# A change to a kernel

A Trainium2 kernel in raw Bass. Each change is traced through the code before it is run; then its result is given, and at the end why.

## The inputs

From the reference program:

~~~python
D_MODEL = 1024
BATCH = 1
SEQ = 512
DEPTH = 1
MIX_WIDTH = D_MODEL
ATTN_WIDTH = D_MODEL // 2
GDN_WIDTH = MIX_WIDTH - ATTN_WIDTH
DIFF_HEAD_DIM = 128
DIFF_QK_DIM = DIFF_HEAD_DIM // 2
DIFF_HEADS = ATTN_WIDTH // DIFF_HEAD_DIM
ATTN_BLOCK = 128
GDN_HEAD_DIM = 128
GDN_HEADS = GDN_WIDTH // GDN_HEAD_DIM
CONV_WIDTH = 4
GDN_CHUNK = 64
IN_COLS = 3 * ATTN_WIDTH + 4 * GDN_WIDTH + 2 * GDN_HEADS
N_KEYS = 128
N_EXPERTS = N_KEYS * N_KEYS
PEER_HEADS = 8
PEER_TOPK = 16
PEER_KEY_DIM = 256
PEER_HALF = PEER_KEY_DIM // 2
PEER_BLOCK = 128
MOD_CHUNKS = 6
NORM_EPS = 1e-6
NEG_INF = -1e30
kernel_name = "hymba_diffattn_gdn_peer_layer"
_drawn_inputs = setup_inputs
def setup_inputs(seed: int = 0) -> dict:
    key = jax.random.key(seed)
    ks = jax.random.split(key, 24)
    D = D_MODEL
    def nrm(k, shape, scale):
        return jax.random.normal(k, shape, jnp.float32) * scale
    dt = jnp.exp(jax.random.uniform(ks[10], (DEPTH, GDN_HEADS), jnp.float32,
                                    minval=math.log(1e-3), maxval=math.log(1e-1)))
    return {
        "x": nrm(ks[0], (BATCH, SEQ, D), 1.0),
        "c": nrm(ks[1], (BATCH, D), 1.0),
        "w_mod": nrm(ks[2], (DEPTH, D, MOD_CHUNKS * D), 0.5 * D ** -0.5),
        "b_mod": nrm(ks[3], (DEPTH, MOD_CHUNKS * D), 0.01),
        "pre_mix_gain": 1.0 + nrm(ks[4], (DEPTH, D), 0.02),
        "post_mix_gain": 1.0 + nrm(ks[5], (DEPTH, D), 0.02),
        "pre_ffn_gain": 1.0 + nrm(ks[6], (DEPTH, D), 0.02),
        "post_ffn_gain": 1.0 + nrm(ks[7], (DEPTH, D), 0.02),
        "w_in": nrm(ks[8], (DEPTH, D, IN_COLS), D ** -0.5),
        "conv_w": nrm(ks[9], (DEPTH, CONV_WIDTH, 3 * GDN_WIDTH), CONV_WIDTH ** -0.5),
        "a_log": jnp.log(jax.random.uniform(ks[11], (DEPTH, GDN_HEADS), jnp.float32,
                                             minval=1.0, maxval=16.0)),
        "dt_bias": dt + jnp.log(-jnp.expm1(-dt)),
        "lambda_q1": nrm(ks[12], (DEPTH, DIFF_QK_DIM), 0.1),
        "lambda_k1": nrm(ks[13], (DEPTH, DIFF_QK_DIM), 0.1),
        "lambda_q2": nrm(ks[14], (DEPTH, DIFF_QK_DIM), 0.1),
        "lambda_k2": nrm(ks[15], (DEPTH, DIFF_QK_DIM), 0.1),
        "attn_norm_gain": 1.0 + nrm(ks[16], (DEPTH, DIFF_HEAD_DIM), 0.02),
        "gdn_norm_gain": 1.0 + nrm(ks[17], (DEPTH, GDN_HEAD_DIM), 0.02),
        "w_out": nrm(ks[18], (DEPTH, MIX_WIDTH, D), MIX_WIDTH ** -0.5),
        "w_query": nrm(ks[19], (DEPTH, D, PEER_HEADS * PEER_KEY_DIM), D ** -0.5),
        "sub_keys": nrm(ks[20], (DEPTH, PEER_HEADS, 2, N_KEYS, PEER_HALF), PEER_HALF ** -0.5),
        "expert_down": nrm(ks[21], (DEPTH, N_EXPERTS, D), D ** -0.5),
        "expert_up": nrm(ks[22], (DEPTH, N_EXPERTS, D), D ** -0.5),
    }
def setup_inputs(seed=0):
    import zlib
    import numpy as np
    out = dict(_drawn_inputs(seed))
    spreads = {}
    factors = {'post_ffn_gain': 8.0, 'lambda_q2': 4.591, 'gdn_norm_gain': 3.018}
    for name, (base, spread) in spreads.items():
        noise = np.random.default_rng([zlib.crc32(name.encode()), seed]).standard_normal(out[name].shape)
        drawn = base * np.exp(spread * noise) if base else spread * noise
        out[name] = __import__('jax').numpy.asarray(drawn.astype(out[name].dtype))
    for name, factor in factors.items():
        out[name] = (out[name] * factor).astype(out[name].dtype)
    return out
~~~

## The kernel

This version passes the check below. Parts that the changes do not touch are left out, as marked.

~~~python
import math
from contextlib import ExitStack
import concourse.bass as bass
from concourse import mybir
F32 = mybir.dt.float32
F32R = mybir.dt.float32r
BF16 = mybir.dt.bfloat16
I32 = mybir.dt.int32
U32 = mybir.dt.uint32
ALU = mybir.AluOpType
ACT = mybir.ActivationFunctionType
AX_X = mybir.AxisListType.X
P = 128
D = 1024
SEQ = 512
KD = D // P
NB = SEQ // P
H = 4
# ... lines 19 to 34 left out
T_DOWN = 52
T_UP = T_DOWN + N_TILES
T_ALL = T_UP + N_TILES
RAW = 4
SPLIT = 2
AHEAD = RAW + 2
# ... lines 41 to 58 left out
GDN_ORDER = (4, 5, 6, 7, 0, 1, 2, 3, 8, 9, 10, 11)
# ... lines 60 to 65 left out
def build(nc, x, c, mod_tiles, mod_bias_col, gain_cols, in_tiles,
# ... lines 67 to 72 left out
    with ExitStack() as ctx:
# ... lines 74 to 76 left out
        def at(name, shape, dt, offset=None):
# ... lines 78 to 80 left out
            offset = cursor[0] if offset is None else offset
# ... lines 82 to 96 left out
        whi = at("whi", [P, SPLIT, D], F32R)
        wlo = at("wlo", [P, SPLIT, D], F32R)
# ... lines 99 to 106 left out
        l2r = at("l2r", [P, 8, SEQ], F32, phase)
        modr = at("modr", [P, 8, D], F32)
        cursor[0] -= 4 * D * 4
        onat = at("onat", [P, NB, D], F32, cursor[0] - 4 * D * 4)
        xs2 = at("xs2", [P, NB, D], F32, cursor[0] - 4 * D * 4)
        kq = cursor[0]
        kaT = at("kaT", [P, H, SEQ], F32)
        qaT = at("qaT", [P, H, SEQ], F32)
        osq = at("osq", [P, NB * D], F32, kq)
        va_at = cursor[0]
        va = at("va", [P, NB, 512], F32)
        zs = at("zs", [P, NB, 512], F32)
        k_at = cursor[0] + 4 * SEQ * 4
        qkvT = at("qkvT", [P, 12, SEQ], F32)
        u = at("u", [P, NB, 512], F32, cursor[0] - 4 * SEQ * 4)
        t_base = cursor[0]
        Tm = at("Tm", [P, NB, 512], F32)
        TT = at("TT", [P, NB, 512], F32)
        PM = at("PM", [P, NB, 512], F32)
        after_t = cursor[0]
        diag = at("diag", [P, NB, P], F32, t_base)
        bias = at("bias", [P, 2, 512], F32, t_base)
        pr = at("pr", [P, 2, 2, 512], F32)
        pT = at("pT", [P, 2, 512], F32)
        rel = at("rel", [P, 512], F32)
        negm = at("negm", [P, 512], F32)
        wk = at("wk", [P, 4, 512], F32, t_base + 2 * 512 * 4)
        vbeta = at("vbeta", [P, NB, 512], F32, after_t)
        c_row = at("c_row", [P, D], F32, after_t + D * 4)
        masks = at("masks", [P, 10, P], F32)
        state = at("state", [P, 512], F32)
        vnew = at("vnew", [P, 512], F32)
        ones = at("ones", [P, P], F32, cursor[0] - 512 * 4)
        mrow = at("mrow", [P, 576], F32, cursor[0] + 3 * P * 4)
        gsm = at("gsm", [P, 288], F32)
        baw = at("baw", [P, KD, 8], F32)
        modcol = at("modcol", [P, 6, KD], F32)
        gcol = at("gcol", [P, 2, KD], F32)
        baT = at("baT", [8, SEQ], F32, kq + 2 * H * SEQ * 4 - SEQ * 4)
        baw_hi = at("baw_hi", [P, KD, 8], F32R, after_t + 2048)
        baw_lo = at("baw_lo", [P, KD, 8], F32R)
        xij = at("xij", [P, 2, P], I32, after_t)
        whi_x = at("whi_x", [P, 2, D // 2], F32R, k_at - 4 * SEQ * 4)
        wlo_x = at("wlo_x", [P, 2, D // 2], F32R)
        whi_y = at("whi_y", [P, 2, D // 2], F32R, k_at + 4 * SEQ * 4)
        wlo_y = at("wlo_y", [P, 2, D // 2], F32R)
        LT = at("LT", [P, NB, 512], F32, acts)
        LM = at("LM", [P, NB, 512], F32)
        QKT = at("QKT", [P, NB, 512], F32)
        wT = at("wT", [P, NB, 512], F32)
        egT = at("egT", [P, NB, 512], F32, cursor[0] - NB * 512 * 4)
        carried = vbeta[:, 0, :]
        E = vbeta
        v_copy = {10: state, 11: vnew}
        def out_weights(n):
            if n % 4 >= 2:
                return ((whi_x, wlo_x), (whi_y, wlo_y))[n % 4 - 2]
            return (whi[:, n % SPLIT, :].rearrange("p (a n) -> p a n", a=2),
                    wlo[:, n % SPLIT, :].rearrange("p (a n) -> p a n", a=2))
        def o_hi(k):
            return act_hi[:, k, :] if k < 4 else act_lo[:, k - 4, :]
        def o_lo(k):
            return act_hi[:, k + 4, :] if k < 4 else act_lo[:, k, :]
        M_NOT_AFTER, M_NOT_U, M_U, M_FIRST, MT = 0, 1, 2, 3, 4
        def mask4(m):
            return masks[:, m, :].unsqueeze(1).to_broadcast([P, H, P])
        def by_head(ap):
            return ap.rearrange("p (h n) -> p h n", h=H)
        conv_w = mrow[:, 0:48].rearrange("p (n j) -> p n j", n=12)
        hgain = mrow[:, 48:50]
        lam_in = mrow[:, 304:560]
        lam = mrow[:, 560:564]
        eps_t = small[:, 0:1]
        ssq = small[:, 4:8]
        rstd = small[:, 8:12]
        ssq2 = small[:, 32:40]
        asm = small[:, 40:52].rearrange("p (s v) -> p s v", s=2)
        rx = small[:, 56:60]
        G_BETA, G_Y, G_AY, G_SP, G_LNB, G_A, G_DEC, G_BEXP, G_LOG = range(9)
        G_C, G_B = G_Y, G_AY
        QK_STEPS = (6, 7, 8, 9)
        VK_STEPS = (13, 15, 17, 19)
        V_STEPS = (6, 7, 8, 12)
# ... lines 190 to 196 stand in the diff
        def g16(i):
            return gsm[:, 16 * i:16 * i + 16]
        g_last = gsm[:, 144:160]
        sums = gsm[:, 216:264]
        cum, cum_last, k_sums, q_sums = (gsm[:, 216 + 16 * i:232 + 16 * i] for i in range(4))
        o_ms = gsm[:, 176:208]
        def heads(g0):
            return o_ms.rearrange("p (b g) -> p b g", b=NB)[:, :, g0:g0 + 4]
        alog4 = gsm[:, 208:212]
        dt4 = gsm[:, 212:216]
        bank = [ctx.enter_context(nc.psum_tensor(f"bank{i}", [P, 512], F32)) for i in range(8)]
        cursor[0] = phase
        S = at("S", [P, NB, 2 * PH, P], F32)
        keys = at("keys", [P, 2 * PH, P], F32)
        qTs = at("qTs", [P, 2, SEQ], F32)
        hfl2 = at("hfl2", [P, 4, SEQ], F32)
        modf = at("modf", [P, 8, D], F32, phase + 32 * 1024)
        zeros = at("zeros", [P, NB * SEQ], F32, kq)
        cursor[0] = phase + 64 * 1024
        whi4 = at("whi4", [P, WSLOT, D], F32R)
        wlo4 = at("wlo4", [P, WSLOT, D], F32R)
        late = cursor[0]
        aout = at("aout", [P, 2, SEQ], F32)
        cand = at("cand", [P, PH, 256], F32)
        match = at("match", [P, PH, TOPK, TOPK], BF16)
        topf = at("topf", [P, 2 * PH, TOPK], BF16)
        best = at("best", [P, PH, TOPK], F32)
        pos = at("pos", [P, P], U32)
        posi = at("posi", [P, P], U32)
        posf = at("posf", [P, P], BF16)
        pick = at("pick", [P, 3, P], F32)
        gsum = at("gsum", [P, 2 * PH], F32)
        esp = at("esp", [P, P], F32)
        first_u = at("first_u", [P, P], U32)
        first_f = at("first_f", [P, P], F32)
        cell = at("cell", [P, P], F32)
        spare = at("spare", [P, P], F32)
        idx_cell = at("idx_cell", [P, NG, P], U32)
        merged = at("merged", [P, NG, P], F32)
        top = at("top", [P, NB, 2 * PH, TOPK], F32)
        topi = at("topi", [P, NB, 2 * PH, TOPK], U32)
        assert cursor[0] <= 228704
        cursor[0] = phase
        a_in = at("a_in", [P, RAW, TD], F32)
        g_in = at("g_in", [P, RAW, TD], F32)
        coef = at("coef", [P, WSLOT, TD], F32)
        chi = at("chi", [P, WSLOT, TD], F32R)
        clo = at("clo", [P, WSLOT, TD], F32R)
        idx_row = at("idx_row", [P, P], U32)
        idx_act = at("idx_act", [P, P], U32)
        gsp = at("gsp", [P, P], F32)
        asp = at("asp", [P, P], F32)
        assert cursor[0] <= phase + 32 * 1024
        rows = at("rows", [P, ROWS, D], F32, phase + 32 * 1024)
        ysq = at("ysq", [P, NB, D], F32, phase + 32 * 1024)
        x1 = at("x1", [P, NB, D], F32, late)
        yo = at("yo", [P, NB, D], F32)
        ysp = at("ysp", [P, D], F32)
        csp = at("csp", [P, P], F32)
        tokcol = small[:, 60:64]
        s_raw = [sem(f"raw_landed{i}") for i in range(RAW)]
        s_hi = sem("split_hi_ready")
        s_lo = sem("split_lo_ready")
        s_used = sem("split_used")
        s_x = [sem(f"x_landed{b}") for b in range(NB)]
        s_crow = sem("c_landed")
        s_cb = sem("c_broadcast")
        s_dg = sem("inverse_root_diagonals")
        s_c = sem("consts_landed")
        s_hc = sem("head_consts_landed")
        s_modl = [sem(f"mod_then_act_landed{i}") for i in range(4)]
        s_modl += [sem(f"mod_then_gates_landed{i}") for i in range(4)]
        s_modu = sem("mod_used")
        s_pool = sem("pool_consts")
        s_xij = sem("masks_made")
        s_cc = sem("c_silu")
        s_cols = sem("mod_columns_read")
        s_ssq = sem("sum_of_squares")
        s_msq = sem("mean_square")
        s_rt = sem("root")
# ... lines 277 to 296 left out
        s_sq = sem("qk_squares")
        s_l2 = sem("q_norm_sums")
# ... lines 299 to 305 left out
        s_mx = sem("attn_max")
# ... lines 307 to 310 left out
        s_av = sem("attn_values")
        s_oa = sem("attn_out_copied")
# ... lines 313 to 385 left out
        def mod_slot(m):
            if m < 16:
                t = modr[:, m % 8, :]
            elif m < 40:
# ... lines 390 to 397 left out
        def _(sp):
# ... lines 399 to 453 left out
            def down_tiles(t0, count):
                with sp.Fori(0, count // 4) as i:
                    for j in range(4):
# ... lines 457 to 460 left out
                        slot = (T_DOWN + AHEAD + j) % RAW
                        dq(raw[:, slot, :], expert_tiles[t + AHEAD]).then_inc(s_raw[slot], 16)
# ... lines 463 to 479 left out
            def up_tile(t, j, raw_more, gates_more):
                slot = (T_UP + AHEAD + j) % RAW
                if raw_more:
                    sp.wait_ge(s_lo, t + (T_UP + AHEAD - RAW + 1))
                    dq(raw[:, slot, :], expert_tiles[t + (N_TILES + AHEAD)]).then_inc(s_raw[slot], 16)
# ... lines 485 to 497 left out
            for b in FINISH:
                for half in range(2):
# ... lines 500 to 504 left out
                    elif half == 0:
# ... lines 506 to 508 left out
        def _(pool):
            g = nc.gpsimd
            g.memset(ident[:], 0.0)
            g.memset(ones[:], 1.0)
# ... lines 513 to 526 left out
            def lo(n, j):
                pool.wait_ge(s_hi, n + 1)
                g.tensor_tensor(wlo[:, j % SPLIT, :], raw[:, j % RAW, :],
                                whi[:, j % SPLIT, :].bitcast(F32), ALU.subtract).then_inc(s_lo, 1)
# ... lines 531 to 614 left out
        def _(act):
            sc = nc.scalar
            def hi(n):
# ... lines 618 to 624 left out
                elif n >= SPLIT:
                    act.wait_ge(s_used, n - SPLIT + 1)
                sc.copy(whi[:, n % SPLIT, :], raw[:, n % RAW, :]).then_inc(s_hi, 1)
# ... lines 628 to 719 left out
            def exps(i):
                act.wait_ge(s_mx, i + 1)
# ... lines 722 to 733 left out
            for s in range(T_OUT - SLOT0):
# ... lines 735 to 738 left out
                if s == H * NB:
                    act.wait_ge(s_used, T_OUT - 1)
                    sc.copy(v_copy[10][:], bank[T_OUT % 2][:]).then_inc(s_vc, 1)
                    act.wait_ge(s_oa, SUMS_AT + 1)
                    sc.activation(k_sums, k_sums, ACT.Ln, bias=eps_t).then_inc(s_l2r, 1)
                    act.wait_ge(s_l2, 1)
                    sc.activation(q_sums, bank[2][:, 0:16], ACT.Ln, bias=eps_t).then_inc(s_l2r, 1)
# ... lines 746 to 749 left out
                if s in (10, 14):
                    g = (s - 10) // 4
                    c0 = GDN_ORDER[4 * g]
                    act.wait_ge(s_conv, 4 * g + 4)
                    sc.activation(qkvT[:, c0:c0 + 4, :], qkvT[:, c0:c0 + 4, :],
# ... lines 755 to 757 left out
                if s in (11, 14):
                    g = (s - 11) // 3
                    c0 = GDN_ORDER[4 * g]
                    act.wait_ge(s_silu, g + 1)
                    for n in range(c0, c0 + 4):
                        sc.activation(l2r[:, n, :], qkvT[:, n, :], ACT.Square).then_inc(s_sq, 1)
# ... lines 764 to 913 left out
                act.wait_ge(s_used, T_QUERY + n + 1)
                if n >= 2:
                    act.wait_ge(s_qs, n - 1)
                sc.copy(qTs[:, n % 2, :], bank[n % 4][:]).then_inc(s_qT, 1)
                if n == 0:
                    act.wait_ge(s_x1o, 16 * NB)
                else:
                    scores_copied(n - 1)
                if n >= 2:
                    hi(T_QUERY + n + 2)
            scores_copied(15)
            def hi_of_down(i, j, t0):
                n = T_DOWN + 3 + t0 + j
                act.wait_ge(s_raw[n % RAW], i * 16 + 16 * (n // RAW + 1))
                sc.copy(whi4[:, n % WSLOT, :], raw[:, n % RAW, :]).then_inc(s_hi, 1)
            def gelu_of(i, j, t0, guarded=True):
                act.wait_ge(s_used, i * 4 + (T_DOWN + t0 + j + 1))
                if guarded:
                    act.wait_ge(s_ast[j % 2], i * 32 + 16 * ((t0 + j) // 2))
                sc.activation(aout[:, j % 2, :], bank[DOWN_BANK[j]][:], ACT.Gelu).then_inc(s_act, 1)
            def down_tiles(t0, count):
                with act.Fori(0, count // 4) as i:
                    for j in range(4):
                        hi_of_down(i, j, t0)
                        gelu_of(i, j, t0)
            def picked_exp(b):
                act.wait_ge(s_best, b + 1)
                sc.activation(pick[:, 2, :], best[:].rearrange("p h k -> p (h k)"),
                              ACT.Exp).then_inc(s_gexp, 1)
            hi(T_DOWN + 2)
            for j in range(4):
                hi_of_down(0, j, 0)
                gelu_of(0, j, 0, j >= 2)
                if j == BEST[0] - 2:
                    picked_exp(0)
            at_tile = 4
            for b in range(1, NB):
                down_tiles(at_tile, BEST[b] - 1 - at_tile)
                at_tile = BEST[b] - 1
                picked_exp(b)
            down_tiles(at_tile, GATE_TILE - at_tile)
            gate_copy(1)
            down_tiles(GATE_TILE, N_TILES - 4 - GATE_TILE)
            def round_coef(t, j):
                act.wait_ge(s_cf, t + 1)
                sc.copy(chi[:, j % WSLOT, :], coef[:, j % WSLOT, :]).then_inc(s_chi, 1)
            for j in range(4):
                hi_of_down(0, j, N_TILES - 4)
                gelu_of(0, j, N_TILES - 4)
                if j >= 1:
                    round_coef(j - 1, j - 1)
            def up_ahead(t, i, j, more):
                if more:
                    act.wait_ge(s_used, t + T_UP)
                    round_coef(t + 3, j + 3)
                    n = T_UP + 3 + j
                    act.wait_ge(s_raw[n % RAW], i * 16 + 16 * (n // RAW + 1))
                    sc.copy(whi4[:, n % WSLOT, :], raw[:, n % RAW, :]).then_inc(s_hi, 1)
            with act.Fori(0, N_TILES // 4 - 1) as i:
                for j in range(4):
                    up_ahead(i * 4 + j, i, j, True)
            up_ahead(N_TILES - 4, N_TILES // 4 - 1, 0, True)
            def out_square(b, half):
                w = slice(half * 512, (half + 1) * 512)
                return sc.activation(ysq[:, b, w], ysp[:, w] if b == NG else bank[2 * b + half][:],
                                     ACT.Square, accum_out=ssq2[:, 2 * b + half:2 * b + half + 1])
            for n, b in enumerate(FINISH):
                for half in range(2):
                    if b < NG:
                        act.wait_ge(s_yb, NB - 1 + 2 * b + half + 1)
                    elif half == 0:
                        act.wait_ge(s_axpy, PICKS)
                    last = out_square(b, half)
                    if half == 0:
                        last.then_inc(s_ysq, 1)
                last.then_inc(s_yq, 1)
                act.wait_ge(s_ym, NB + n + 1)
                sc.activation(rstd[:, b:b + 1], rstd[:, b:b + 1], ACT.Sqrt).then_inc(s_yr, 1)
        @block.tensor
        def _(pe):
# ... lines 994 to 1003 stand in the diff
                    mm(out_bank[:], whi[:, slot, w], act_hi[:, k, :], start=(k == 0), stop=False)
                    mm(out_bank[:], whi[:, slot, w], act_lo[:, k, :], start=False, stop=False)
                    last = mm(out_bank[:], wlo[:, slot, w], act_hi[:, k, :], start=False,
                              stop=(k == KD - 1))
                last.then_inc(s_used, 1)
            def natural_tile(slot, q, banks):
                for b in range(NB):
                    for kk in range(2):
                        k = 2 * q + kk
                        w = slice(kk * 512, (kk + 1) * 512)
                        a = slice(b * P, (b + 1) * P)
                        mm(banks[b][:], act_hi[:, k, a], whi[:, slot, w], start=(k == 0), stop=False)
                        mm(banks[b][:], act_hi[:, k, a], wlo[:, slot, w], start=False, stop=False)
                        last = mm(banks[b][:], act_lo[:, k, a], whi[:, slot, w], start=False,
                                  stop=(k == KD - 1))
                last.then_inc(s_used, 1)
            pe.wait_ge(s_pool, 1)
            pe.wait_ge(s_crow, 16)
            for half in range(2):
                last = mm(bank[half][:], ones[0:1, :], c_row[0:1, half * 512:(half + 1) * 512],
                          start=True, stop=True)
            last.then_inc(s_cb, 1)
            for _ in range(WARM):
                mm(bank[2][:, 0:P], ident[:], ident[:], start=True, stop=True)
            pe.wait_ge(s_cc, 1)
            pe.wait_ge(s_dg, 1)
            for k in range(KD):
                for b in range(NB):
                    last = mm(bank[k][:, b * P:(b + 1) * P], xn[:, b, k * P:(k + 1) * P], diag[:, b, :],
                              start=True, stop=True)
                last.then_inc(s_xT, 1)
            def natural_by_block(q):
                for kk in range(2):
                    k = 2 * q + kk
                    pe.wait_ge(s_hlo, k + 1)
                    w = slice(kk * 512, (kk + 1) * 512)
                    for b in range(NB):
                        a = slice(b * P, (b + 1) * P)
                        mm(bank[b][:], act_hi[:, k, a], whi[:, 0, w], start=(k == 0), stop=False)
                        mm(bank[b][:], act_hi[:, k, a], wlo[:, 0, w], start=False, stop=False)
                        last = mm(bank[b][:], act_lo[:, k, a], whi[:, 0, w], start=False, stop=False)
                last.then_inc(s_used, 1)
            for n in range(T_KQ):
                split_wait(n)
                if n < 2:
                    pe.wait_ge(s_xcp, (3, KD - 1)[n])
                if n in (0, 2):
                    natural_by_block(n // 2)
                else:
                    pe.wait_ge(s_hlo, n // 2 * 2 + 2)
                    natural_tile(n % SPLIT, n // 2, bank[4:8] if n % 2 else bank[0:4])
            pe.wait_ge(s_nat, NB)
            pe.wait_ge(s_bas, 2)
            for k in range(KD):
                mm(bank[2][0:8, :], baw_hi[:, k, :], act_hi[:, k, :], start=(k == 0), stop=False)
                mm(bank[2][0:8, :], baw_hi[:, k, :], act_lo[:, k, :], start=False, stop=False)
                last = mm(bank[2][0:8, :], baw_lo[:, k, :], act_hi[:, k, :], start=False,
                          stop=(k == KD - 1))
            last.then_inc(s_baT, 1)
            for n in range(T_KQ, SLOT0):
                split_wait(n)
                column_tile(n % SPLIT, bank[n % 2])
            pe.wait_ge(s_bac, 1)
            for b in range(NB):
                last = nc.tensor.transpose(bank[3][:, b * 8:b * 8 + 8], baT[:, b * P:(b + 1) * P],
                                           ident[0:8, 0:8])
            last.then_inc(s_ba, 1)
            def scores(i):
                h, b = divmod(i, NB)
                if i == 0:
                    pe.wait_ge(s_lam, 2)
                if i == 1:
                    pe.wait_ge(s_nat, 2 * NB)
                if b == 0:
                    pe.wait_ge(s_kq, 2 * h + 2)
                if i >= 2:
                    pe.wait_ge(s_mx, i - 1)
                for m in range(2):
                    r = slice(m * QK, (m + 1) * QK)
                    last = mm(bank[2 + 2 * (i % 2) + m][:, 0:(b + 1) * P], qaT[r, h, b * P:(b + 1) * P],
                              kaT[r, h, 0:(b + 1) * P], start=True, stop=True)
                last.then_inc(s_sc, 1)
            def transposes(i):
                pe.wait_ge(s_pd, i + 1)
                if i >= 1:
                    pe.wait_ge(s_ptc, i)
                for j in range(i % NB + 1):
                    last = nc.tensor.transpose(bank[6][:, j * P:(j + 1) * P],
                                               pr[:, i % 2, 0, j * P:(j + 1) * P], ident[:])
                last.then_inc(s_pt, 1)
            def values(i):
                h, b = divmod(i, NB)
                pe.wait_ge(s_ptc, i + 1)
# ... lines 1097 to 1117 stand in the diff
                return slice(h * HD, (h + 1) * HD)
            def rows_of(column, t, to):
                for h in range(H):
                    last = mm(to[:, hs(h)], g16(column)[:, 4 * t + h:4 * t + h + 1].to_broadcast([P, P]),
                              ident[:], start=True, stop=True)
                last.then_inc(s_row, 1)
            def grams(t0):
                for t in (t0, t0 + 1):
                    if t == 1:
                        pe.wait_ge(s_vc, 1)
                    if t >= 2:
                        pe.wait_ge(s_du[0], t - 1)
                    for h in range(H):
                        last = mm(bank[GRAM_BANK[t]][:, hs(h)], qkvT[:, 4 + h, blk(t)], qkvT[:, 4 + h, blk(t)],
                                  start=True, stop=True)
                    last.then_inc(s_kg, 1)
            for s in range(T_OUT - SLOT0):
                n = SLOT0 + s
                split_wait(n)
                if n - 2 < T_GDN:
                    pe.wait_ge(s_kq, n - 2 - T_KQ + 1)
                else:
                    pe.wait_ge(s_conv, n - 2 - T_GDN + 1)
                if n == T_OUT - 1:
                    pe.wait_ge(s_gcol2, 1)
                    pe.wait_ge(s_mx, H * NB)
                    for t in range(NB):
                        if t == NB - 1:
                            pe.wait_ge(s_l2r, 2)
# ... lines 1147 to 1160 stand in the diff
                    values(s - 2)
            def first_transposes(t):
                pe.wait_ge(s_t0, t + 1)
                for h in range(H):
                    last = nc.tensor.transpose(bank[T1_BANK[t]][:, hs(h)], TT[:, t, hs(h)], ident[:])
                last.then_inc(s_t1, 1)
            def c_rows(t):
                if t == 0:
                    pe.wait_ge(s_gcol2, 2)
                    pe.wait_ge(s_oa, H * NB)
                elif t >= 2:
                    pe.wait_ge(s_ce, t - 1)
                rows_of(G_C, t, bank[7 - t % 2])
            first_transposes(0)
            first_transposes(1)
            c_rows(0)
            def qk_products(t):
                if t < 2:
                    pe.wait_ge(s_ce, 3 + t)
                else:
                    pe.wait_ge(s_vtd, t - 1)
                for h in range(H):
                    last = mm(bank[7 - t % 2][:, hs(h)], qkvT[:, 4 + h, blk(t)], qkvT[:, h, blk(t)],
                              start=True, stop=True)
                last.then_inc(s_kg, 1)
            def vk_transposes(t):
                if t == 0:
                    pe.wait_ge(s_silu, 3)
                pe.wait_ge(s_vtd, NB + t)
                for h in range(H):
                    nc.tensor.transpose(bank[6][:, hs(h)], qkvT[:, 8 + h, blk(t)], ident[:])
                for h in range(H):
                    last = nc.tensor.transpose(bank[7][:, hs(h)], qkvT[:, 4 + h, blk(t)], ident[:])
                last.then_inc(s_vt, 1)
            def level_p(n):
                t = n % NB
                pe.wait_ge(s_lm, n + 1)
                if n < NB:
                    pe.wait_ge(s_td, n + 1)
                    if n == 1:
                        pe.wait_ge(s_vc, 2)
                else:
                    pe.wait_ge(s_tm, n - NB + 1)
                if n >= 2:
                    pe.wait_ge(s_pc, n - 1)
                for h in range(H):
                    last = mm(bank[t % 2][:, hs(h)], LM[:, t, hs(h)], Tm[:, t, hs(h)], start=True, stop=True)
                last.then_inc(s_pp, 1)
            def level_t(n):
                k, t = divmod(n, NB)
                pe.wait_ge(s_pc, n + 1)
                if n < NB:
                    pe.wait_ge(s_td, min(n + 2, NB))
                else:
                    pe.wait_ge(s_tc, n - NB + 1)
                if n >= 2:
                    pe.wait_ge(s_tm, n - 1)
                for h in range(H):
                    last = mm(bank[2 + t % 2][:, hs(h)], TT[:, t, hs(h)], PM[:, t, hs(h)],
                              start=True, stop=True)
                last.then_inc(s_tt, 1)
            def t_transposes(n):
                t = n % NB
                pe.wait_ge(s_tm, n + 1)
                if n == 0:
                    pe.wait_ge(s_td, NB)
                if n >= 2:
                    pe.wait_ge(s_tc, n - 1)
                for h in range(H):
                    last = nc.tensor.transpose(bank[4 + t % 2][:, hs(h)], Tm[:, t, hs(h)], ident[:])
                last.then_inc(s_tr, 1)
            def join_p(t):
                n = 5 * NB + t
                pe.wait_ge(s_tm, 4 * NB + t + 1)
                pe.wait_ge(s_pc, n - 1)
                for h in range(H):
                    last = mm(bank[t % 2][CJ:P, h * CJ:(h + 1) * CJ], LT[:, t, h * HD + CJ:(h + 1) * HD],
                              Tm[:, t, h * HD:h * HD + CJ], start=True, stop=True)
                last.then_inc(s_pp, 1)
            def join_t(t):
# ... lines 1241 to 1250 left out
            for n in range(6 * NB + 1):
                if n < 5 * NB:
                    level_p(n)
                elif n < 6 * NB:
# ... lines 1255 to 1257 left out
                elif n > 5 * NB:
# ... lines 1259 to 1401 left out
            for n in range(2, 17):
                if n < 16:
# ... lines 1404 to 1406 left out
                    column_tile(n % SPLIT, bank[n % 4])
                for m in range(2) if n == 2 else (n - 1,):
                    key_scores(m)
            def down_tile(i, j, free):
# ... lines 1411 to 1414 left out
                column_tile(j, bank[DOWN_BANK[j]], None, whi4, wlo4)
# ... lines 1416 to 1463 left out
        def _(dve):
# ... lines 1465 to 1514 left out
            def weight_low(n):
                dve.wait_ge(s_hi, n + 1)
                tt(wlo[:, n % SPLIT, :], raw[:, n % RAW, :], whi[:, n % SPLIT, :].bitcast(F32),
# ... lines 1518 to 1606 left out
            def biased(i):
# ... lines 1608 to 1621 left out
                last.then_inc(s_mx, 1)
# ... lines 1623 to 1633 left out
            def attn_out(i):
                h, b = divmod(i, NB)
                dve.wait_ge(s_av, i + 1)
                if i == SUMS_AT:
# ... lines 1638 to 1647 left out
            def q_column():
                dve.wait_ge(s_l2r, 2)
                stt(out=g16(G_C), in0=q_sums, scalar=-0.5, in1=cum, op0=ALU.mult, op1=ALU.add)
# ... lines 1651 to 1871 left out
            def top16(lists, between):
# ... lines 1873 to 1885 left out
                splits(between[0])
                v.drain()
                places(lists[:half], first)
                splits(between[1])
                places(lists[half:], first)
                splits(between[2])
                v.drain()
                struck(lists[:half])
                splits(between[3])
                struck(lists[half:])
                splits(between[4])
                v.drain()
                maxima(lists, second)
                splits(between[5])
                v.drain()
                places(lists[:half], second)
                splits(between[6])
                places(lists[half:], second)
                splits(between[7])
# ... lines 1905 to 2138 left out
~~~

## The check

Each version is built for the chip and then run in the instruction-level simulator with its race detector on. The run must end, and the outputs must be finite and agree with the reference within bounds. A version can fail by a data race, a semaphore race, a deadlock, NaN or inf, wrong values, a read of memory that it has not written, or a refusal by the build. The simulator fills memory that was never written with NaN and refuses most reads of bytes that still belong to an earlier tile.

## Change 1, to the kernel above

~~~diff
--- before.py
+++ after.py
@@ -190,7 +190,7 @@
         CONV_STEPS = {10: (3, 4, 5), 11: (9, 10, 11)}
         CROW_STEPS = (1, 4, 5)
         CEXP_STEPS = (2, 3, 5, 6)
-        SUMS_AT = 10
+        SUMS_AT = 11
         ROW_BANK = (3, 4, 5, 2)
         GRAM_BANK = (6, 0, 3, 4)
         T1_BANK = (5, 2, 3, 4)
@@ -994,10 +994,10 @@
             mm = nc.tensor.matmul
             def split_wait(n):
                 pe.wait_ge(s_lo, n + 1)
-            def column_tile(slot, out_bank, h_low=None, whi=whi, wlo=wlo, between=None):
+            def column_tile(slot, out_bank, h_low=None, whi=whi, wlo=wlo, between=None, at=(2, 4)):
                 for k in range(KD):
-                    if between is not None and k in (2, 4):
-                        between(k - 2)
+                    if between is not None and k in at:
+                        between(k - at[0])
                     if h_low is not None:
                         pe.wait_ge(s_hlo, h_low + k + 1)
                     w = slice(k * P, (k + 1) * P)
@@ -1097,21 +1097,28 @@
                 if i >= 1:
                     pe.wait_ge(s_oa, i)
                 if i == SUMS_AT:
-                    pe.wait_ge(s_sq, 4)
                     mm(bank[7][:, P:P + 16], masks[:, M_U, :], g16(G_LOG), start=True, stop=True)
                     mm(bank[7][:, P + 16:P + 32], ones[:], g16(G_LOG), start=True, stop=True)
-                    norm_sums(4, bank[7], P + 32)
                 for j in range(b + 1):
                     last = mm(bank[7][:, 0:HD], pT[:, i % 2, j * P:(j + 1) * P],
                               va[:, j, h * HD:(h + 1) * HD], start=(j == 0), stop=(j == b))
                 last.then_inc(s_av, 1)
-            def norm_sums(c0, to, w0):
-                for t in range(NB):
-                    for h in range(H):
-                        w = w0 + 4 * t + h
-                        last = mm(to[:, w:w + 1], l2r[:, c0 + h, t * P:(t + 1) * P], ones[:, 0:1],
-                                  start=True, stop=True)
+            def norm_sums(c0, to, w0, t):
+                if t == 0:
+                    pe.wait_ge(s_sq, 4 if c0 else 8)
+                for h in range(H):
+                    w = w0 + 4 * t + h
+                    last = mm(to[:, w:w + 1], l2r[:, c0 + h, t * P:(t + 1) * P], ones[:, 0:1],
+                              start=True, stop=True)
                 return last
+            def k_sums_between(k):
+                norm_sums(4, bank[7], P + 32, k // 2)
+            def q_sums_between(k):
+                if k == 0:
+                    pe.wait_ge(s_mx, H * NB - 1)
+                last = norm_sums(0, bank[2], 0, k // 2)
+                if k == 6:
+                    last.then_inc(s_l2, 1)
             def blk(t):
                 return slice(t * P, (t + 1) * P)
             def hs(h):
@@ -1147,14 +1154,14 @@
                         rows_of(G_B, t, bank[ROW_BANK[t]])
                     values(s - 2)
                     column_tile(n % SPLIT, bank[n % 2], between=grams)
+                elif s == SUMS_AT + 2:
+                    column_tile(n % SPLIT, bank[n % 2], between=k_sums_between, at=(1, 3, 5, 7))
+                elif s == H * NB:
+                    column_tile(n % SPLIT, bank[n % 2], between=q_sums_between, at=(1, 3, 5, 7))
                 else:
                     column_tile(n % SPLIT, bank[n % 2])
                 if s < H * NB:
                     scores(s)
-                if s == H * NB:
-                    pe.wait_ge(s_sq, 8)
-                    pe.wait_ge(s_mx, H * NB - 1)
-                    norm_sums(0, bank[2], 0).then_inc(s_l2, 1)
                 if 1 <= s <= H * NB:
                     transposes(s - 1)
                 if 2 <= s <= H * NB:
~~~

### Trace

1. The diff in order.
 - `SUMS_AT` goes from 10 to 11. It is used in `values` (PE), in `attn_out` (DVE), in ACT's `act.wait_ge(s_oa, SUMS_AT + 1)` and in PE's new `elif s == SUMS_AT + 2`.
 - `column_tile` gains `at=(2, 4)`, the values of k at which `between` is called, with `k - at[0]` as argument.
 - `values` loses `pe.wait_ge(s_sq, 4)` and `norm_sums(4, bank[7], P + 32)`.
 - `norm_sums` now does one block t, with `s_sq` waited at t == 0. `k_sums_between` writes bank 7 and `q_sums_between` writes bank 2, waiting on `s_mx` and raising `s_l2`.
 - In the slot loop, s == 13 and s == 16 pass these hooks, and the old q block after `column_tile` goes.

2. Hook arguments. With `at=(1, 3, 5, 7)`, k - 1 gives 0, 2, 4, 6, so `k // 2` gives t = 0, 1, 2, 3. KD is 8, so k reaches 7. The default `(2, 4)` gives `grams` 0 and 2, the same as `between(k - 2)`. `column_tile(j, bank[DOWN_BANK[j]], None, whi4, wlo4)` still binds by position. The local name `at` hides the allocator only inside `column_tile`, which allocates nothing. This hunk is sound.

3. Loop constants. `natural_tile(n % SPLIT, n // 2, ...)` over four q's gives T_KQ = 8. Eight k/q tiles (`2 * h + 2` for H = 4) suggest T_GDN = 16, and twelve tiles of qkvT suggest T_OUT = 28. `values(s - 2)` must reach i = 15, so s reaches 17 and SLOT0 is 10. Step 13 is n = 23, step 16 is n = 26, and step 17 is n = 27 = T_OUT - 1. The `n == T_OUT - 1` branch does not swallow either new branch.

4. Are all k sums in bank 7 before DVE reads them? Step 13 runs `column_tile` with the hook, then `scores(13)`, `transposes(12)` and `values(11)`. `values(11)` writes the cum columns and increments `s_av` to 12. MATMULs complete in program order, as the Trainium skill's tensor engine page states, so an increment on the last one covers the earlier sums. `attn_out(11)` waits `s_av >= 12`. The producer side of the read is ordered.

5. Do the later start flags spoil the sums? The cum matmuls and `values(11)` clear the written-bits of bank 7 by `start=True`. They clear bits and not data, and every sum is a single finished start/stop matmul. Its value stays until it is read.

6. Who still uses bank 7 when the k hook begins? `values(10)` ran at the end of step 12, writing `bank[7][:, 0:HD]` and raising `s_av` to 11. `attn_out(10)` then waits `dve.wait_ge(s_av, i + 1)` = 11 and takes that result from bank 7; its body is left out, but its increment is `s_oa`, which `values` uses as the bank's release: `if i >= 1: pe.wait_ge(s_oa, i)`. For bank 7 to be free of `attn_out(10)`, PE needs `s_oa >= 11`.

7. In the old code the k sums stood below that wait inside `values(SUMS_AT)`, so they inherited the release of the previous readout (`s_oa >= 10` for i = 10). Now they stand in step 13's `column_tile`, and `s_oa >= 11` comes only in `values(11)`, later in the same step. The last `s_oa` wait that PE has passed is 10, from `values(10)`, which covers `attn_out(9)` only.

8. Does another PE wait between `values(10)` and the hook order it? The waits are these.
 - `split_wait(23)`: `s_lo >= 24`. The slot comes free once tile 21 of step 11 is used, so the data dependence does not need `values(10)`.
 - `n - 2 = 21` is not below T_GDN, so `s_conv >= 6`, the release of tile 21, which PE produced in step 11, before `values(10)`.
 - `norm_sums` at t == 0: `s_sq >= 4`, the four ACT squares issued in ACT's step 11 after `s_silu >= 1`.
 None counts the readout of `values(10)`. The order of the conv and `attn_out` on DVE stands in left-out lines. If the sixth conv came after `attn_out(10)` in that queue, the wait might order the pair incidentally; nothing printed says so.

9. Is the overlap a real conflict although the columns differ? The hook writes columns 160 to 175 and DVE reads 0 to 127, on all 128 partitions of one 2 KiB bank. The Trainium skill's PSUM page says a TensorE write and a VectorE access to the same bank and quadrant at once raise a collision even on disjoint columns, and that the guard has to be by bank. Three matmuls (k = 0) stand between `values(10)` and the first sum. The middle hook calls k = 3 and 5 and the last, k = 7, add no wait, as `s_sq` is tested only at t == 0.

10. The q hook at step 16. It waits `s_sq >= 8` at t == 0, preceded by `s_mx >= 15`. Bank 2 was last written by `scores(14)`, and `scores(15)` uses banks 4 and 5. `s_mx` 15 is the same release as the removed block's. `last.then_inc(s_l2, 1)` fires at k == 6, that is at t = 3, after all 16 columns. Both removed waits survive.

11. Could the q hook deadlock? ACT at s == 16 waits `s_used >= 27`, tile 26, which now contains the q hook. That hook needs `s_sq` 8 from ACT's step 14 and `s_mx` 15, fed by `scores(14)`. Both precede, so the printed waits form no cycle. ACT then needs `s_oa >= 12`, and `values(11)` was issued in step 13.

12. Operands. `ones[:, 0:1]` shares bytes with `vnew`. The q sums run inside tile 26, ahead of tile 27, whose output `v_copy[11]` takes into `vnew`; the printed copy at s == 16 goes to `state`. l2r chunks 4 to 7 come under the first four `s_sq`, chunks 0 to 3 under the next four, agreeing with `GDN_ORDER`. Types and shapes are the old ones.

13. Weighing. Hooks, counts, q sums and values hold on the printed lines. The k hook lost its bank release: PE may write bank 7 while DVE is still reading the result of `values(10)`. The printed waits do not order that pair, so a reported bank race in step 13 is the likely first failure. The remaining doubt is an incidental order through `s_conv` or `s_lo` in unseen DVE lines.

Verdict before the run: it fails with a data race (chance of passing: 30 in 100).

### Result

The version failed with a data race.

~~~text
PsumBankConflict: PSUM bank conflict (core 0): DVE READ(bank7) and the earlier PE WRITE(bank7) both use PSUM bank 7, partitions 0-31, and nothing orders them: the earlier instruction is PE instruction #734 and engine DVE is only synchronized with PE instructions through #707.
Prior Instruction I-5123 :  PE Matmult out=[dt.float32@bank7_set+171:[[512, 128], [1, 1]]] in=[dt.float32@ones_94_set:[[128, 128], [1, 1]], dt.float32@l2r_68_set+3840:[[4096, 128], [1, 128]]] start_tensor_calc=True stop_tensor_calc=True tile_size=(128, 128) tile_position=(0, 0) 
Current Instruction I-7892 : DVE TensorCopy wait:S[attn_values]>=11 out=[dt.float32@onat_70_set+2304:[[4096, 128], [1, 128]]] in=[dt.float32@bank7_set:[[512, 128], [1, 128]]]  update:S[attn_out_copied]++1
~~~

## Trying a fix

Steps 6 to 9 of the trace already found this. The write at `bank7_set+171` is column `P + 32 + 11`: t = 2, h = 3. The DVE read waiting `attn_values>=11` is `attn_out(10)`. PE #707 ends `values(10)`; 15 tile matmuls and 12 sums lead to #734. The hook needs `s_oa >= SUMS_AT`.

~~~diff
--- before.py
+++ after.py
@@ -1113,4 +1113,6 @@
                 return last
             def k_sums_between(k):
+                if k == 0:
+                    pe.wait_ge(s_oa, SUMS_AT)
                 norm_sums(4, bank[7], P + 32, k // 2)
             def q_sums_between(k):
~~~

The wait for 11 readouts puts every k sum after `attn_out(10)`, and PE order covers the later hooks. The new risk is a cycle, had that readout needed tile 23; but DVE was synchronized only through #707, before that tile. For q, `transposes(14)` already implies `s_mx` 15, so its wait adds no cycle. The doubt is left-out DVE code that may need the cumulative columns before `attn_out(11)`. Chance of passing: 85 in 100.

The patched version passed the check.

The run confirms that the wait orders the pair and closes no cycle; the patched version was not run on a chip. It cures the fault and keeps both hooks. It gives up one overlap: the k sums and the rest of tile 23 stand behind the readout of `values(10)`. The q hook already has its `s_mx` wait. That `transposes(14)` implies `s_mx` 15 rests partly on left-out lines, since what raises `s_pd` is not printed.

## Why change 1 failed

The deciding rule is on the Trainium skill's PSUM page: a PE write and a DVE access to one bank and quadrant need an order, even on different columns. Before the change, the k sums were protected by `pe.wait_ge(s_oa, i)` in `values`, which stood in front of them.

A chip would be harmed if the two overlap in time: the page gives a `PSUM_COLLISION` and mostly wrong read data. Not run.

The trace in hindsight. The forecast was right. Steps 6 to 9 decided it, and they hold: the sums left the shelter of `s_oa`, and bank 7 is guarded by bank, not by column.

Steps 6 and 8 leaned on left-out DVE lines, the body of `attn_out` and the place of the conv. The message settles both: the copy reads `bank7`, and "nothing orders them", so neither `s_conv` nor `s_lo` ordered the pair. The clean findings on the q hook fit the patched version, which keeps that hook unchanged and passes.

To carry over. When matmuls into a shared PSUM bank are moved on the PE queue, list the waits they stood behind and check that every other engine's earlier access to the same bank and quadrants is still ordered before them, even where the columns differ.
